# A change to a kernel

A Trainium2 kernel in raw Bass. Each change is traced through the code before it is run; then its result is given, and at the end why.

## The inputs

From the reference program:

~~~python
D_MODEL = 1024
BATCH = 1
SEQ = 512
DEPTH = 2
DEC_BATCH = 8
DEC_SEQ = 8
PAST_LEN = 4096
PAGE_SIZE = 128
D_MIX = D_MODEL
LRU_WIDTH = D_MIX // 4
LRU_BLOCKS = 4
LRU_BLOCK_W = LRU_WIDTH // LRU_BLOCKS
LRU_CONV_W = 4
LRU_C = 8.0
SC_WIDTH = D_MIX // 4
SC_CONV_W = 3
MLA_HEADS = 8
QK_NOPE = 64
QK_ROPE = 32
V_HEAD = (D_MIX - LRU_WIDTH - SC_WIDTH) // MLA_HEADS
Q_LORA = 256
KV_LORA = 128
ROPE_THETA = 10000.0
Q_BLOCK = 128
SM_SCALE = (QK_NOPE + QK_ROPE) ** -0.5
N_IN = 2 * LRU_WIDTH + 3 * SC_WIDTH + Q_LORA + KV_LORA + QK_ROPE
N_GROUPS = 4
EXPERTS_PER_GROUP = 4
N_EXPERTS = N_GROUPS * EXPERTS_PER_GROUP
TOP_K = 2
D_FF_EXPERT = D_MODEL // 4
ALPHA = (2 * DEPTH) ** 0.25
BETA = (8 * DEPTH) ** -0.25
LN_EPS = 1e-5
RMS_EPS = 1e-6
kernel_name = "hymba_rglru_sconv_mla_hmoe_step"
~~~

The reference program's inputs, by name, type and shape:

~~~text
x_prompt: float32 [1, 512, 1024]
x_sample: float32 [8, 8, 1024]
cache_ckv: float32 [2, 320, 128, 128]
cache_krope: float32 [2, 320, 128, 32]
state_lru_h: float32 [2, 8, 256]
state_lru_conv: float32 [2, 8, 3, 256]
state_sconv: float32 [2, 8, 2, 256]
page_table: int32 [8, 32]
w_in: float32 [2, 1024, 1696]
lru_conv_w: float32 [2, 4, 256]
lru_conv_b: float32 [2, 256]
lru_gate_x_w: float32 [2, 4, 64, 64]
lru_gate_x_b: float32 [2, 256]
lru_gate_a_w: float32 [2, 4, 64, 64]
lru_gate_a_b: float32 [2, 256]
lru_lambda: float32 [2, 256]
sc_conv_w: float32 [2, 3, 256]
q_norm_g: float32 [2, 256]
kv_norm_g: float32 [2, 128]
w_uq: float32 [2, 256, 768]
w_uk: float32 [2, 128, 8, 64]
w_uv: float32 [2, 128, 8, 64]
w_out: float32 [2, 1024, 1024]
ln_mix_g: float32 [2, 1024]
ln_mix_b: float32 [2, 1024]
router_group_w: float32 [2, 1024, 4]
router_group_b: float32 [2, 4]
router_expert_w: float32 [2, 1024, 16]
router_expert_b: float32 [2, 16]
w_gate: float32 [2, 16, 1024, 256]
w_up: float32 [2, 16, 1024, 256]
w_down: float32 [2, 16, 256, 1024]
ln_ffn_g: float32 [2, 1024]
ln_ffn_b: float32 [2, 1024]
~~~

## The kernel

This version passes the check below. Parts that the changes do not touch are left out, as marked.

~~~python
from contextlib import ExitStack
import numpy as np
import concourse.bass as bass
from concourse import mybir
F32 = mybir.dt.float32
I32 = mybir.dt.int32
ALU = mybir.AluOpType
ACT = mybir.ActivationFunctionType
AX = mybir.AxisListType.X
P = 128
D = 1024
DEPTH = 2
SEQ = 512
NB = 8
NS = 8
NTOK = SEQ + NB * NS
TILES = 5
HALF = NTOK // 2
KC = D // P
W = 256
NH, NOPE, ROPE, VH = 8, 64, 32, 64
QK = NOPE + ROPE
QL, R = 256, 128
PAST, PAGE = 4096, 128
KEYS_ROW = 8
# ... lines 26 to 28 left out
NE, FF = 16, 256
C = 128
SCALE = QK ** -0.5
# ... lines 32 to 37 stand in the diff
LA = 3 + SEQ + NB * (3 + NS)
LZ = 2 + SEQ + NB * (2 + NS)
LP = 604
# ... lines 41 to 48 stand in the diff
LOADS = [10, 9, 9, 9, 10, 10]
# ... lines 50 to 55 left out
def rows(t):
    return P if t < 4 else NTOK - SEQ
def cols(t):
    return slice(P * t, P * t + rows(t))
# ... lines 60 to 67 left out
    def __init__(self, eng, sem, base=0):
        self.eng, self.sem, self.base, self.n = eng, sem, base, 0
# ... lines 70 to 72 left out
    def settle(self):
        self.eng.wait_ge(self.sem, self.base + self.n)
    def link(self, ins):
        self(ins)
        self.settle()
def build(nc, a, o):
    ctx = ExitStack()
    with ctx:
        def sb(name, shape, dt=F32):
            return ctx.enter_context(nc.sbuf_tensor(name, shape, dt))
        lasting = {}
        for name in ["x_loaded", "table_loaded", "const_loaded", "xs_zeroed", "zero_ready",
                     "dve_start", "layer_end", "layer_go"]:
            lasting[name] = ctx.enter_context(nc.semaphore(name))
        x_loaded, table_loaded, const_loaded = (lasting[n] for n in ["x_loaded", "table_loaded", "const_loaded"])
        xs_zeroed, zero_ready = (lasting[n] for n in ["xs_zeroed", "zero_ready"])
        dve_start, layer_end, layer_go = (lasting[n] for n in ["dve_start", "layer_end", "layer_go"])
# ... lines 90 to 95 stand in the diff
            s = ctx.enter_context(nc.semaphore(name))
            per_layer.append(s)
            return s
        dve_own, act_own = sem("dve_own"), sem("act_own")
        held = sem("held")
        par_loaded, uq_loaded, uk_loaded = sem("par_loaded"), sem("uq_loaded"), sem("uk_loaded")
        gatew_loaded, rout_loaded, kvg_loaded, ln_loaded = sem("gatew_loaded"), sem("rout_loaded"), sem("kvg_loaded"), sem("ln_loaded")
        xt_made, xt_act, xt_dve = sem("xt_made"), sem("xt_act"), sem("xt_dve")
# ... lines 104 to 110 left out
        kn_made, kn_taken, v_made, v_taken, kr_ready = sem("kn_made"), sem("kn_taken"), sem("v_made"), sem("v_taken"), sem("kr_ready")
# ... lines 112 to 118 stand in the diff
        ql_made, ql_taken, qr_ready, q4_loaded = sem("ql_made"), sem("ql_taken"), sem("qr_ready"), sem("q4_loaded")
# ... lines 120 to 126 left out
        olt_made, olt_taken = sem("olt_made"), sem("olt_taken")
# ... lines 128 to 137 stand in the diff
        dn_made, ye_act, ye_dve = sem("dn_made"), sem("ye_act"), sem("ye_dve")
# ... lines 139 to 141 left out
        v_used, out_stored, states_stored = sem("v_used"), sem("out_stored"), sem("states_stored")
# ... lines 143 to 145 left out
        X = sb("X", [P, TILES, D])
        xt_mem = sb("xt_mem", [P, KC * NTOK])
        ring = sb("ring", [P, RING, SLAB])
        catT = sb("catT", [P, KC, NTOK])
# ... lines 150 to 157 left out
        wr = sb("wr", [P, KC, 20])
        par = sb("par", [P, 2, NPAR])
        kvg = sb("kvg", [P, R])
        rbias = sb("rbias", [P, 20])
        const = sb("const", [P, NCONST])
        zero = sb("zero", [P, 256])
        arena = sb("arena", [P, 17800])
        small = sb("small", [P, 64])
        first_row = sb("first_row", [P, 1])
        idx_f = sb("idx_f", [P, NB * CHUNKS])
        idx_i = sb("idx_i", [P, NB * CHUNKS], I32)
        PN = sb("PN", [P, PAIRS * 64])
# ... lines 170 to 175 stand in the diff
        QTp = xt_mem[0:QK, 0:NH * SEQ].rearrange("p (h t) -> p h t", h=NH)
        QTs = xt_mem[0:QK, NH * SEQ:KC * NTOK].rearrange("p (h t) -> p h t", h=NH)
# ... lines 178 to 186 left out
        ident = const[:, C_ID:C_ID + P]
        tri = const[:, C_TRI:C_TRI + P]
        ones = const[:, C_ONE:C_ONE + P]
        mask = const[:, C_MASK:C_MASK + SEQ]
        mask_new = const[:, C_NEW:C_NEW + PAIRS * 64]
# ... lines 192 to 199 stand in the diff
        at = [0]
        def take(n):
            at[0] += n
            assert at[0] <= 17800, at[0]
            return arena[:, at[0] - n:at[0]]
        def v3(ap, k):
            return ap.rearrange("p (a b) -> p a b", a=k)
# ... lines 207 to 227 left out
        kv_at = at[0]
# ... lines 229 to 237 left out
        VV = v3(take(2 * D), 2)
        xe_at = at[0]
        XE = v3(take(2 * D), 2)
        XET = take(2 * D).rearrange("p (b k n) -> p b k n", b=2, k=KC)
        SG = v3(take(2 * 2 * C), 2)
        HT = take(2 * 2 * C).rearrange("p (b k n) -> p b k n", b=2, k=2)
        YE = v3(take(2 * D), 2)
# ... lines 245 to 251 stand in the diff
        MC, RS = small[0:64, 32:33], small[0:64, 33:34]
# ... lines 253 to 259 stand in the diff
        def slot_of(e_half, par_, k):
# ... lines 261 to 285 left out
        def _(sp):
# ... lines 287 to 293 left out
            with sp.Fori(0, DEPTH) as l:
# ... lines 295 to 374 left out
                sp.wait_ge(scattered, l * (16 * 2 * TILES) + 16 * 2 * TILES)
# ... lines 376 to 382 left out
                with sp.Fori(0, 6) as i:
                    moe_step(2 * i + 1, 1)
# ... lines 385 to 390 stand in the diff
# ... lines 391 to 397 left out
                for q in range(2):
                    sp.wait_ge(ye_stored[q], 16 * NE // 2)
# ... lines 400 to 430 left out
        def _(pool):
            pool.memset(zero[:, :], 0.0).then_inc(zero_ready, 1)
            with pool.Fori(0, DEPTH) as l:
                pool.dma_start(table, a["page_table"].partition_broadcast(P)).then_inc(table_loaded, 16)
                def gather(u):
# ... lines 436 to 440 left out
                    pool.indirect_dma_start(out=kv_slot(u), out_offset=None, in_=a["cache"],
                                            in_offset=bass.IndirectOffsetOnAxis(ap=idx_i[:, col:col + 1], axis=0)
# ... lines 443 to 448 left out
# ... lines 449 to 469 stand in the diff
                pool.drain()
                pool.sem_clear(layer_range)
                pool.sem_inc(layer_go, 1)
        @block.scalar
        def _(act):
            with act.Fori(0, DEPTH) as l:
# ... lines 476 to 485 left out
                def xt_copy(n, tiles=range(TILES)):
                    for t in tiles:
                        act.wait_ge(xt_made, 10 * n + 2 * t + 1)
                        act.activation(xT[:, 0:4, cols(t)], v3(PS[:, 4 * n + (2 * t) % 4, :], 4)[:, :, 0:rows(t)], ACT.Copy
                                       ).then_inc(xt_act, 1)
# ... lines 491 to 609 left out
                for n in range(1, HALVES + 1):
# ... lines 611 to 615 left out
                    if n == 1:
                        act.wait_ge(ptn_made, 1)
                        act.activation(PTN, PS[0:64, 7, :], ACT.Copy).then_inc(ptn_taken, 1)
# ... lines 619 to 644 stand in the diff
                def silu(e, q):
                    act.wait_ge(gu_made, e + 1)
                    act.activation(SG[:, q, :], PS[:, 2 + q, 0:2 * C], ACT.Silu).then_inc(silu_ready, 1)
                def ye_copy(e, q, wait_store):
# ... lines 649 to 651 left out
                    act.activation(YE[:, q, 0:512], PS[:, 4 + 2 * q, :], ACT.Copy).then_inc(ye_act, 1)
# ... lines 653 to 670 left out
                with act.If(n_over > 0):
                    with act.Fori(0, n_over) as i:
# ... lines 673 to 675 left out
                        act.activation(SG[:, 0, :], PS[:, 2, 0:2 * C], ACT.Silu).then_inc(ov_act, 1)
                        act.wait_ge(ov_pe, 3 * i + 3)
                        act.wait_ge(ye_stored[0], 16 * NE // 2)
                        act.activation(YE[:, 0, 0:512], PS[:, 4, :], ACT.Copy).then_inc(ov_act, 1)
                norms(1)
                act.drain()
                act.sem_inc(layer_end, 1)
                act.wait_ge(layer_go, l + 1)
        @block.vector
        def _(dve):
# ... lines 686 to 694 stand in the diff
                own = Own(dve, dve_own)
                def xt_copy(n, tiles=range(TILES)):
                    for t in tiles:
                        dve.wait_ge(xt_made, 10 * n + 2 * t + 2)
                        dve.tensor_copy(xT[:, 4:8, cols(t)], v3(PS[:, 4 * n + (2 * t + 1) % 4, :], 4)[:, :, 0:rows(t)]
                                        ).then_inc(xt_dve, 1)
# ... lines 701 to 932 left out
                for q in range(2):
# ... lines 934 to 1074 stand in the diff
                def h_mul(e, q):
                    dve.wait_ge(silu_ready, e + 1)
                    dve.tensor_tensor(HT[:, q, :, :], v3(SG[:, q, :], 2), v3(PS[:, 2 + q, 2 * C:4 * C], 2), ALU.mult).then_inc(h_ready, 1)
# ... lines 1078 to 1100 left out
                with dve.If(n_over > 0):
                    with dve.Fori(0, n_over) as i:
# ... lines 1103 to 1105 left out
                        dve.tensor_tensor(HT[:, 0, :, :], v3(SG[:, 0, :], 2), v3(PS[:, 2, 2 * C:4 * C], 2), ALU.mult).then_inc(ov_dve, 1)
                        dve.wait_ge(ov_pe, 3 * i + 3)
# ... lines 1108 to 1129 stand in the diff
        @block.tensor
        def _(pe):
# ... lines 1132 to 1150 stand in the diff
# ... lines 1151 to 1389 left out
                def values():
# ... lines 1391 to 1393 left out
                    ins.then_inc(yc_made, 1)
# ... lines 1395 to 1446 stand in the diff
                        for i in range(4):
                            ins = pe.transpose(PS[:, half, P * i:P * i + C], src[:, 4 * half + i::KC], ident)
                        if ins_sem is xet_made or half == 1:
# ... lines 1450 to 1524 left out
def _constants():
# ... lines 1526 to 1534 left out
    pos = np.concatenate([np.arange(SEQ), PAST + np.arange(NB * NS) % NS, np.zeros(64)]).astype(np.float32)
    freqs = np.float32(10000.0) ** (-np.arange(16, dtype=np.float32) / np.float32(16))
    ang = pos[:, None] * freqs[None, :]
    both = np.concatenate([np.cos(ang), np.sin(ang)], 1).reshape(TILES, P, 32)
# ... lines 1539 to 1547 stand in the diff
# ... lines 1548 to 1592 left out
    for k, shape in _OUTS:
# ... lines 1594 to 1597 left out
~~~

## The check

Each version is built for the chip and then run in the instruction-level simulator with its race detector on. The run must end, and the outputs must be finite and agree with the reference within bounds. A version can fail by a data race, a semaphore race, a deadlock, NaN or inf, wrong values, a read of memory that it has not written, or a refusal by the build. The simulator fills memory that was never written with NaN and refuses most reads of bytes that still belong to an earlier tile.

## Change 1, to the kernel above

~~~diff
--- before.py
+++ after.py
@@ -32,6 +32,8 @@
 ALPHA = (2 * DEPTH) ** 0.25
 LN_EPS, RMS_EPS = 1e-5, 1e-6
 MORE = (NTOK - 1) // C
+ORDER = [0, 1, 2, 4, 3]
+EARLY = 3
 OVER = 2 * NTOK // (C + 1)
 SLOTS = (NE + OVER) * C
 NEG = -1e30
@@ -41,8 +43,8 @@
 P_CW, P_CB, P_GXB, P_GAB, P_LAM, P_SW, P_QG, P_H0, P_CS, P_SS = 0, 4, 5, 6, 7, 8, 11, 12, 20, 44
 NPAR = 60
 ST_H, ST_C, ST_S, NST = 0, 9, 36, 54
-C_ID, C_TRI, C_ONE, C_MASK, C_NEW, C_CS, C_SEL, C_P16, C_VAL, C_PRI, C_EC, C_GAP, C_IOTA, NCONST = np.cumsum(
-    [0, 128, 128, 128, 512, 256, 160, 8, 1, 5, 4, 16, 16, 16]).tolist()
+C_ID, C_TRI, C_ONE, C_MASK, C_NEW, C_CS, C_SEL, C_P16, C_LIM, C_PRI, C_EC, C_GAP, C_IOTA, NCONST = np.cumsum(
+    [0, 128, 128, 128, 512, 256, 160, 8, 1, 4, 16, 16, 16, 16]).tolist()
 RING = 6
 SLAB = KC * W
 FIRST_E = 12
@@ -90,6 +92,7 @@
         ring_loaded = [ctx.enter_context(nc.semaphore(f"ring_loaded{i}")) for i in range(RING)]
         kv_loaded = [ctx.enter_context(nc.semaphore(f"kv_loaded{i}")) for i in range(KVS)]
         scattered = ctx.enter_context(nc.semaphore("scattered"))
+        scattered2 = ctx.enter_context(nc.semaphore("scattered2"))
         g_loaded = [ctx.enter_context(nc.semaphore(f"g_loaded{i}")) for i in range(4)]
         per_layer = []
         def sem(name):
@@ -112,7 +115,6 @@
         loga_ready, expa_ready, mult2_ready, mult_ready = sem("loga_ready"), sem("expa_ready"), sem("mult2_ready"), sem("mult_ready")
         lam_exp, lam_ln = sem("lam_exp"), sem("lam_ln")
         st_ready, st_made, st_taken = sem("st_ready"), sem("st_made"), sem("st_taken")
-        mixed_ab = sem("mixed_ab")
         s_made, s_taken, nm_ready, p_ready = sem("s_made"), sem("s_taken"), sem("nm_ready"), sem("p_ready")
         pt_made, pt_taken, pv_made, o_ready, ot_made, ot_taken = (
             sem("pt_made"), sem("pt_taken"), sem("pv_made"), sem("o_ready"), sem("ot_made"), sem("ot_taken"))
@@ -128,10 +130,9 @@
         yc_made, yc_act, yc_dve = sem("yc_made"), sem("yc_act"), sem("yc_dve")
         y_made, y_taken = sem("y_made"), sem("y_taken")
         var_ready, std_ready, x_ready = sem("var_ready"), sem("std_ready"), sem("x_ready")
-        rt_made, lg_ready, re_ready, le_ready, ree_ready = (
-            sem("rt_made"), sem("lg_ready"), sem("re_ready"), sem("le_ready"), sem("ree_ready"))
-        m_ready, pos_made, slots_ready = sem("m_ready"), sem("pos_made"), sem("slots_ready")
-        ax_ready = sem("ax_ready")
+        x1_made, x1_taken = sem("x1_made"), sem("x1_taken")
+        rt_made, lg_ready, re_ready = sem("rt_made"), sem("lg_ready"), sem("re_ready")
+        m_ready, pos_made, early_ready, slots_ready = sem("m_ready"), sem("pos_made"), sem("early_ready"), sem("slots_ready")
         xe_loaded = [sem("xe_loaded0"), sem("xe_loaded1")]
         xet_made, xet_act, xet_dve = sem("xet_made"), sem("xet_act"), sem("xet_dve")
         gu_made, silu_ready, h_ready = sem("gu_made"), sem("silu_ready"), sem("h_ready")
@@ -170,6 +171,8 @@
         stat = sb("stat", [P, 48])
         w12 = sb("w12", [P, 2, TILES])
         slot_i = sb("slot_i", [P, 2, TILES], I32)
+        slot_a = sb("slot_a", [P, 2, EARLY], I32)
+        slot_b = sb("slot_b", [P, 2, EARLY], I32)
         over_i = sb("over_i", [1, 1 + OVER], I32)
         PS = ctx.enter_context(nc.psum_tensor("PS", [P, 8, 512], F32))
         xT = xt_mem[:, :].rearrange("p (c t) -> p c t", c=KC)
@@ -192,8 +195,8 @@
         cs = const[:, C_CS:C_CS + 160].rearrange("p (t n) -> p t n", t=TILES)
         sel = const[:, C_SEL:C_SEL + PAGES_CH]
         p16 = const[:, C_P16:C_P16 + 1]
-        valid = const[:, C_VAL:C_VAL + TILES]
-        pri = const[:, C_PRI:C_PRI + 4]
+        limits = const[:, C_LIM:C_LIM + MORE]
+        pri = const[:, C_PRI:C_PRI + NE]
         first_slot = const[:, C_EC:C_EC + NE]
         gap = const[:, C_GAP:C_GAP + NE]
         iota = const[0:1, C_IOTA:C_IOTA + OVER]
@@ -245,7 +248,23 @@
         g_at = at[0]
         take(4 * D)
         G = [v3(arena[:, at_:at_ + 2 * D], 2) for at_ in (g_at, g_at + 2 * D, xe_at, xe_at + 2 * D)]
-        rt = take(1200)
+        rt_at = [g_at]
+        def r_take(n):
+            rt_at[0] += n
+            assert rt_at[0] <= kv_at, rt_at[0]
+            return arena[:, rt_at[0] - n:rt_at[0]]
+        def r5(n):
+            return v3(r_take(TILES * n), TILES)
+        GE, EL, EQ, POSF, DG = r5(4), r5(NE), r5(NE), r5(NE), r5(5)
+        MM = r_take(3 * TILES * NE).rearrange("p (k t e) -> p k t e", k=3, t=TILES)
+        GEA = v3(r_take(EARLY * NE), EARLY)
+        PICK = r_take(2 * TILES * NE)
+        SC = v3(r_take(8 * TILES), 8)
+        SL = v3(r_take(2 * TILES), 2)
+        OTC = v3(r_take(NE * MORE), NE)
+        OT, INC, OB, CUM = r_take(NE + 1), r_take(NE + 1), r_take(NE), r_take(NE)
+        OVF = r_take(1 + OVER)[0:1, :]
+        OVT = PICK[0:1, 0:OVER * NE].rearrange("p (i e) -> p i e", i=OVER)
         SSQ, RST = small[:, 0:10], small[:, 10:20]
         sp8, lam_t = small[:, 20:22], small[:, 22:26]
         MX, NM = small[:, 26:29], small[:, 29:32]
@@ -253,7 +272,7 @@
         BN = sb("BN", [P, 2, 16])
         LSUM = sb("LSUM", [P, 4, NH])
         RL = sb("RL", [P, 4, NH])
-        eps = sb("eps", [P, 2])
+        eps = sb("eps", [P, 3])
         HS = sb("HS", [P, 2, NB])
         xs = nc.dram_tensor("xs", (SLOTS, D), F32, kind="Internal").ap()
         ys = nc.dram_tensor("ys", (SLOTS, D), F32, kind="Internal").ap()
@@ -385,6 +404,8 @@
                     moe_step(2 * i + 2, 0)
                 moe_step(13, 1)
                 moe_step(14, 0, load_x=False, load_gu=False)
+                sp.wait_ge(scattered2, l * (16 * 2 * EARLY) + 16 * 2 * EARLY)
+                sp.sem_inc(held, 1)
                 n_over = sp.value_load(over_i[0:1, 0:1], min_val=0, max_val=OVER)
                 def next_slabs(early, ns):
                     with sp.If((n_over < 1) if early else (n_over > 0)):
@@ -449,21 +470,33 @@
                 pool.wait_ge(states_stored, 1)
                 for u in range(KVS_RING, KV_USES):
                     gather(u)
+                def scatter(idx, p, k, signal, **limit):
+                    t = ORDER[p]
+                    pool.indirect_dma_start(out=xs, out_offset=bass.IndirectOffsetOnAxis(ap=idx[0:rows(t), k, p:p + 1], axis=0),
+                                            in_=X[0:rows(t), t, :], in_offset=None, **limit).then_inc(signal, 16)
+                pool.wait_ge(early_ready, 1)
+                pool.wait_ge(xs_zeroed, 32)
+                pool.wait_ge(x_ready, EARLY)
+                for p in range(EARLY):
+                    for k in range(2):
+                        scatter(slot_a, p, k, scattered, bounds_check=SLOTS - 1, oob_is_err=False)
                 pool.wait_ge(slots_ready, 1)
-                pool.wait_ge(xs_zeroed, 32)
                 pool.wait_ge(x_ready, TILES)
-                for t in range(TILES):
+                for p in range(EARLY, TILES):
                     for k in range(2):
-                        pool.indirect_dma_start(out=xs, out_offset=bass.IndirectOffsetOnAxis(ap=slot_i[0:rows(t), k, t:t + 1], axis=0),
-                                                in_=X[0:rows(t), t, :], in_offset=None).then_inc(scattered, 16)
+                        scatter(slot_i, p, k, scattered)
+                pool.wait_ge(slots_ready, 2)
+                for p in range(EARLY):
+                    for k in range(2):
+                        scatter(slot_b, p, k, scattered2, bounds_check=SLOTS - 1, oob_is_err=False)
                 pool.wait_ge(ov_done, 1)
-                for t in range(TILES):
-                    if t >= 4:
-                        pool.wait_ge(v_used, t - 3)
+                for p, t in enumerate(ORDER):
+                    if p >= 4:
+                        pool.wait_ge(v_used, p - 3)
                     for k in range(2):
-                        pool.indirect_dma_start(out=G[t % 4][0:rows(t), k, :], out_offset=None, in_=ys,
-                                                in_offset=bass.IndirectOffsetOnAxis(ap=slot_i[0:rows(t), k, t:t + 1], axis=0)
-                                                ).then_inc(g_loaded[t % 4], 16)
+                        pool.indirect_dma_start(out=G[p % 4][0:rows(t), k, :], out_offset=None, in_=ys,
+                                                in_offset=bass.IndirectOffsetOnAxis(ap=slot_i[0:rows(t), k, p:p + 1], axis=0)
+                                                ).then_inc(g_loaded[p % 4], 16)
                 pool.wait_ge(x_ready, 2 * TILES)
                 pool.wait_ge(layer_end, l * 4 + 4)
                 pool.sem_inc(held, 1)
@@ -619,26 +652,32 @@
                     if n % 2 == 1:
                         weights(n // 2)
                         o0_copy(n - 1)
-                def norms(n, tiles=range(TILES)):
-                    for t in tiles:
-                        r = rows(t)
-                        act.wait_ge(var_ready, n * TILES + t + 1)
-                        act.activation(BN[0:r, t % 2, 14:15], BN[0:r, t % 2, 13:14], ACT.Sqrt, bias=eps[0:r, 1:2]
+                def norms(n, places=range(TILES)):
+                    for p in places:
+                        r = rows(ORDER[p])
+                        act.wait_ge(var_ready, n * TILES + p + 1)
+                        act.activation(BN[0:r, p % 2, 14:15], BN[0:r, p % 2, 13:14], ACT.Sqrt, bias=eps[0:r, 1 + n:2 + n]
                                        ).then_inc(std_ready, 1)
+                def x1_copy(p):
+                    t = ORDER[p]
+                    for half in range(2):
+                        act.wait_ge(x1_made, 2 * p + half + 1)
+                        act.activation(xT[:, 4 * half:4 * half + 4, cols(t)], v3(PS[:, 4 + 2 * (p % 2) + half, :], 4)[:, :, 0:rows(t)], ACT.Copy
+                                       ).then_inc(x1_taken, 1)
                 norms(0, [0])
                 act.wait_ge(yc_made, 1)
                 act.activation(catT[0:64, 4:8, SEQ:NTOK], v3(PS[0:64, 5, 0:256], 4), ACT.Copy).then_inc(yc_act, 1)
-                norms(0, range(1, 4))
-                xt_copy(1, range(4))
+                norms(0, [1])
+                x1_copy(0)
+                x1_copy(1)
+                norms(0, [2])
+                x1_copy(2)
+                norms(0, [3])
+                x1_copy(3)
                 norms(0, [4])
-                xt_copy(1, [4])
+                x1_copy(4)
                 act.wait_ge(lg_ready, 1)
-                act.activation(rt[:, 100:120], rt[:, 100:120], ACT.Exp).then_inc(re_ready, 1)
-                act.wait_ge(le_ready, 1)
-                act.activation(rt[:, 240:260], rt[:, 240:260], ACT.Exp).then_inc(ree_ready, 1)
-                act.wait_ge(scattered, l * (16 * 2 * TILES) + 16 * 2 * TILES)
-                act.activation(X[:, 0:4, :], X[:, 0:4, :], ACT.Copy, scale=ALPHA)
-                act.activation(X[0:64, 4, :], X[0:64, 4, :], ACT.Copy, scale=ALPHA).then_inc(ax_ready, 1)
+                act.activation(DG, DG, ACT.Exp).then_inc(re_ready, 1)
                 def xet_copy(e, q):
                     act.wait_ge(xet_made, 2 * e + 1)
                     act.activation(XET[:, q, 0:4, :], v3(PS[:, 0, :], 4), ACT.Copy).then_inc(xet_act, 1)
@@ -686,9 +725,10 @@
             dve.memset(PT[64:P, 4, :], 0.0).then_inc(dve_start, 1)
             dve.memset(eps[:, 0:1], RMS_EPS).then_inc(dve_start, 1)
             dve.memset(eps[:, 1:2], LN_EPS).then_inc(dve_start, 1)
+            dve.memset(eps[:, 2:3], LN_EPS / ALPHA ** 2).then_inc(dve_start, 1)
             dve.memset(small[:, :], 1.0).then_inc(dve_start, 1)
             dve.memset(first_row[:, :], 0.0).then_inc(dve_start, 1)
-            dve.wait_ge(dve_start, 5)
+            dve.wait_ge(dve_start, 6)
             dve.wait_ge(const_loaded, 16)
             layer_rows = float(a["cache"].shape[0] // DEPTH)
             with dve.Fori(0, DEPTH) as l:
@@ -934,141 +974,137 @@
                     dve.tensor_copy(OLT.rearrange("p h (j q s) -> p j q h s", j=NB // 2, q=2)[:, :, q],
                                     PS[:, 4, :].rearrange("p (j q h s) -> p j q h s", j=NB // 2, q=2, h=NH)[:, :, q]
                                     ).then_inc(olt_taken, 1)
-                def stats(n, t):
-                    r, v, bn = rows(t), VV[0:rows(t), t % 2, :], BN[0:rows(t), t % 2, :]
+                def stats(p):
+                    r = rows(ORDER[p])
+                    v, bn = VV[0:r, p % 2, :], BN[0:r, p % 2, :]
                     own(dve.bn_stats(bn[:, 0:6], v[:, 0:512]))
                     own.link(dve.bn_stats(bn[:, 6:12], v[:, 512:1024]))
                     dve.bn_aggr(bn[:, 12:14], bn[:, 0:12]).then_inc(var_ready, 1)
-                def inverse(n, t):
-                    bn = BN[0:rows(t), t % 2, :]
-                    dve.wait_ge(std_ready, n * TILES + t + 1)
+                def inverse(n, p):
+                    bn = BN[0:rows(ORDER[p]), p % 2, :]
+                    dve.wait_ge(std_ready, n * TILES + p + 1)
                     own(dve.reciprocal(bn[:, 15:16], bn[:, 14:15]))
-                def gain(n, t):
-                    r, v, bn = rows(t), VV[0:rows(t), t % 2, :], BN[0:rows(t), t % 2, :]
+                def gain(p):
+                    t = ORDER[p]
+                    r = rows(t)
+                    v, bn = VV[0:r, p % 2, :], BN[0:r, p % 2, :]
                     own.link(dve.scalar_tensor_tensor(out=v, in0=v, scalar=bn[:, 12:13], in1=ln_rows[0:r, 0, :], op0=ALU.subtract, op1=ALU.mult))
                     dve.scalar_tensor_tensor(out=X[0:r, t, :], in0=v, scalar=bn[:, 15:16], in1=ln_rows[0:r, 1, :], op0=ALU.mult, op1=ALU.add
                                              ).then_inc(x_ready, 1)
-                def residual(t):
-                    r, b = rows(t), 2 * (t % 2)
-                    dve.wait_ge(y_made, t + 1)
-                    if t >= 2:
-                        dve.wait_ge(x_ready, t - 1)
+                def residual(p):
+                    t = ORDER[p]
+                    r = rows(t)
+                    dve.wait_ge(y_made, p + 1)
+                    if p >= 2:
+                        dve.wait_ge(x_ready, p - 1)
                     if t == 4:
                         for q in range(2):
-                            ins = dve.scalar_tensor_tensor(out=VV[0:64, 0, 512 * q:512 * q + 512], in0=X[0:64, 4, 512 * q:512 * q + 512], scalar=ALPHA,
-                                                           in1=PS[64 * q:64 * q + 64, q, :], op0=ALU.mult, op1=ALU.add)
+                            ins = dve.scalar_tensor_tensor(out=VV[0:64, p % 2, 512 * q:512 * q + 512], in0=X[0:64, 4, 512 * q:512 * q + 512], scalar=ALPHA,
+                                                           in1=PS[64 * q:64 * q + 64, 2, :], op0=ALU.mult, op1=ALU.add)
                         ins.then_inc(y_taken, 1)
-                        dve.wait_ge(y_taken, t + 1)
-                        stats(0, t)
-                        return
-                    dve.scalar_tensor_tensor(out=VV[0:r, t % 2, :], in0=X[0:r, t, :], scalar=ALPHA,
-                                             in1=PS[0:r, b:b + 2, :].rearrange("p a b -> p (a b)"),
-                                             op0=ALU.mult, op1=ALU.add).then_inc(y_taken, 1)
-                    dve.wait_ge(y_taken, t + 1)
-                    stats(0, t)
+                    else:
+                        b = 2 * (t % 2) if p < EARLY else 0
+                        dve.scalar_tensor_tensor(out=VV[0:r, p % 2, :], in0=X[0:r, t, :], scalar=ALPHA,
+                                                 in1=PS[0:r, b:b + 2, :].rearrange("p a b -> p (a b)"),
+                                                 op0=ALU.mult, op1=ALU.add).then_inc(y_taken, 1)
+                    dve.wait_ge(y_taken, p + 1)
+                    stats(p)
                 dve.wait_ge(ln_loaded, 16)
-                for t in range(4):
-                    residual(t)
-                    if t >= 1:
-                        gain(0, t - 1)
-                    if t == 1:
-                        dve.wait_ge(yc_made, 1)
-                        dve.tensor_copy(catT[64:P, 4:8, SEQ:NTOK], v3(PS[0:64, 6, 0:256], 4)).then_inc(yc_dve, 1)
-                    inverse(0, t)
-                gain(0, 3)
-                xt_copy(1, [0, 1])
-                residual(4)
-                xt_copy(1, [2, 3])
-                inverse(0, 4)
-                gain(0, 4)
-                xt_copy(1, [4])
-                def r5(lo, *dims):
-                    n = int(np.prod(dims))
-                    ap = rt[:, lo:lo + TILES * n].rearrange("p (t n) -> p t n", t=TILES)
-                    return ap if len(dims) == 1 else ap.rearrange("p t (g e) -> p t g e", g=dims[0])
-                LG = r5(0, 20)
-                GE, EE = r5(100, 4), r5(240, 4)
-                G1, E1, E2 = r5(120, 4), r5(260, 4), r5(280, 4)
-                TMP, PR = r5(140, 16), r5(220, 4)
-                sc5 = rt[:, 300:380].rearrange("p (k t) -> p k t", k=16)
-                MM = rt[:, 400:640].rearrange("p (k t e) -> p k t e", k=3, t=TILES)
-                CUM = rt[:, 640:640 + 96].rearrange("p (t e) -> p t e", t=TILES + 1)
-                SL = r5(740, 16)
-                NE_, OT, INC, OB = (rt[:, 820 + 16 * k:836 + 16 * k] for k in range(4))
-                T2 = r5(890, 16)
-                OVT = rt[0:1, 980:980 + OVER * NE].rearrange("p (i e) -> p i e", i=OVER)
-                OVF = rt[0:1, 1120:1120 + 1 + OVER]
-                def bc(ap, n):
-                    return ap.unsqueeze(2).to_broadcast([P, TILES, n])
-                def first_of(dst, val, top):
-                    own.link(dve.tensor_tensor(dst, val, bc(top, 4), ALU.is_equal))
-                    own.link(dve.tensor_tensor(PR, dst, pri.unsqueeze(1).to_broadcast([P, TILES, 4]), ALU.mult))
-                    own.link(dve.tensor_reduce(sc5[:, 15, :], PR, AX, ALU.max))
-                    own.link(dve.tensor_tensor(dst, PR, bc(sc5[:, 15, :], 4), ALU.is_equal))
-                dve.wait_ge(rt_made, 1)
-                dve.wait_ge(rout_loaded, 32)
-                own.link(dve.memset(LG[:, 4, :], 0.0))
-                own(dve.tensor_tensor(LG[:, 0:4, :], v3(PS[:, 2, 0:128], 4)[:, :, 0:20],
-                                      rbias[:, :].unsqueeze(1).to_broadcast([P, 4, 20]), ALU.add))
-                own.link(dve.tensor_tensor(LG[0:64, 4, :], PS[0:64, 2, 128:148], rbias[0:64, :], ALU.add))
-                own.link(dve.tensor_reduce(sc5[:, 0, :], LG[:, :, 0:4], AX, ALU.max))
-                dve.tensor_tensor(GE, LG[:, :, 0:4], bc(sc5[:, 0, :], 4), ALU.subtract).then_inc(lg_ready, 1)
-                dve.wait_ge(re_ready, 1)
-                own(dve.tensor_reduce(sc5[:, 1, :], GE, AX, ALU.add))
-                own.link(dve.tensor_reduce(sc5[:, 2, :], GE, AX, ALU.max))
-                own.link(dve.reciprocal(sc5[:, 3, :], sc5[:, 1, :]))
-                own.link(dve.tensor_tensor(sc5[:, 3, :], sc5[:, 3, :], sc5[:, 2, :], ALU.mult))
-                first_of(G1, GE, sc5[:, 2, :])
-                el = LG[:, :, 4:20].rearrange("p t (g e) -> p t g e", g=4)
-                t4 = TMP.rearrange("p t (g e) -> p t g e", g=4)
-                own.link(dve.tensor_tensor(t4, el, G1.unsqueeze(3).to_broadcast([P, TILES, 4, 4]), ALU.mult))
-                own.link(dve.tensor_reduce(EE, t4.rearrange("p t g e -> p t e g"), AX, ALU.add))
-                own.link(dve.tensor_reduce(sc5[:, 4, :], EE, AX, ALU.max))
-                dve.tensor_tensor(EE, EE, bc(sc5[:, 4, :], 4), ALU.subtract).then_inc(le_ready, 1)
-                dve.wait_ge(ree_ready, 1)
-                own.link(dve.tensor_reduce(sc5[:, 5, :], EE, AX, ALU.max))
-                first_of(E1, EE, sc5[:, 5, :])
-                own.link(dve.scalar_tensor_tensor(out=EE, in0=E1, scalar=-2.0, in1=EE, op0=ALU.mult, op1=ALU.add))
-                own.link(dve.tensor_reduce(sc5[:, 6, :], EE, AX, ALU.max))
-                first_of(E2, EE, sc5[:, 6, :])
-                own.link(dve.tensor_tensor(G1, G1, bc(valid, 4), ALU.mult))
-                g4 = G1.unsqueeze(3).to_broadcast([P, TILES, 4, 4])
-                for k, e in enumerate([E1, E2]):
-                    own.link(dve.tensor_tensor(MM[:, k, :, :].rearrange("p t (g e) -> p t g e", g=4), g4,
-                                               e.unsqueeze(2).to_broadcast([P, TILES, 4, 4]), ALU.mult))
-                own(dve.memset(CUM[:, 0, :], 0.0))
-                own.link(dve.tensor_tensor(MM[:, 2, :, :], MM[:, 0, :, :], MM[:, 1, :, :], ALU.add))
-                for t in range(TILES):
-                    own.link(dve.tensor_tensor(CUM[:, t + 1, :], CUM[:, t, :], MM[:, 2, t, :], ALU.add))
-                dve.sem_inc(m_ready, 1)
-                own.link(dve.tensor_tensor(sc5[:, 7, :], sc5[:, 5, :], sc5[:, 6, :], ALU.add))
-                own.link(dve.reciprocal(sc5[:, 7, :], sc5[:, 7, :]))
-                own.link(dve.tensor_tensor(sc5[:, 7, :], sc5[:, 7, :], sc5[:, 3, :], ALU.mult))
-                own(dve.tensor_tensor(w12[:, 0, :], sc5[:, 5, :], sc5[:, 7, :], ALU.mult))
-                own(dve.tensor_tensor(w12[:, 1, :], sc5[:, 6, :], sc5[:, 7, :], ALU.mult))
+                own(dve.memset(OT[:, 0:1], 0.0))
+                def norm_mix(p):
+                    residual(p)
+                    inverse(0, p)
+                    gain(p)
+                norm_mix(0)
+                norm_mix(1)
+                dve.wait_ge(yc_made, 1)
+                dve.tensor_copy(catT[64:P, 4:8, SEQ:NTOK], v3(PS[0:64, 6, 0:256], 4)).then_inc(yc_dve, 1)
+                norm_mix(2)
+                norm_mix(3)
+                def over16(ap, n):
+                    return ap.unsqueeze(2).to_broadcast([P, n, NE])
+                def each(ap, n):
+                    return ap.unsqueeze(1).to_broadcast([P, n, ap.shape[1]])
+                def route(p0, p1):
+                    n = p1 - p0
+                    lg = v3(PS[:, 3, 32 * p0:32 * p1], n)
+                    lg_g, lg_e = lg[:, :, 0:4], lg[:, :, 4:20].rearrange("p t (g e) -> p t g e", g=4)
+                    ge, el, eq = GE[:, p0:p1, :], EL[:, p0:p1, :], EQ[:, p0:p1, :]
+                    g_max, g_top, m1, t1, m2, t2 = (SC[:, k, p0:p1] for k in range(6))
+                    own.link(dve.tensor_reduce(g_max, lg_g, AX, ALU.max))
+                    own.link(dve.tensor_tensor(ge, lg_g, g_max.unsqueeze(2).to_broadcast([P, n, 4]), ALU.is_equal))
+                    own.link(dve.tensor_tensor(ge, ge, each(pri[:, 0:4], n), ALU.mult))
+                    own.link(dve.tensor_reduce(g_top, ge, AX, ALU.max))
+                    own.link(dve.tensor_tensor(ge, ge, g_top.unsqueeze(2).to_broadcast([P, n, 4]), ALU.subtract))
+                    own.link(dve.scalar_tensor_tensor(out=el.rearrange("p t (g e) -> p t g e", g=4), in0=ge.unsqueeze(3).to_broadcast([P, n, 4, 4]),
+                                                      scalar=-NEG, in1=lg_e, op0=ALU.mult, op1=ALU.add))
+                    for k, (m, top) in enumerate([(m1, t1), (m2, t2)]):
+                        mm = MM[:, k, p0:p1, :]
+                        own.link(dve.tensor_reduce(m, el, AX, ALU.max))
+                        own.link(dve.tensor_tensor(eq, el, over16(m, n), ALU.is_equal))
+                        own.link(dve.tensor_tensor(eq, eq, each(pri, n), ALU.mult))
+                        own.link(dve.tensor_reduce(top, eq, AX, ALU.max))
+                        own.link(dve.tensor_tensor(mm, eq, over16(top, n), ALU.is_equal))
+                        if k == 0:
+                            own.link(dve.scalar_tensor_tensor(out=el, in0=mm, scalar=NEG, in1=el, op0=ALU.mult, op1=ALU.add))
+                    dve.tensor_tensor(MM[:, 2, p0:p1, :], MM[:, 0, p0:p1, :], MM[:, 1, p0:p1, :], ALU.add).then_inc(m_ready, 1)
+                    own(dve.tensor_tensor(DG[:, p0:p1, 0:4], lg_g, g_max.unsqueeze(2).to_broadcast([P, n, 4]), ALU.subtract))
+                    own(dve.tensor_tensor(DG[:, p0:p1, 4], m2, m1, ALU.subtract))
+                def pick(dst, places, p0, p1):
+                    n = p1 - p0
+                    both = PICK[:, 0:2 * n * NE].rearrange("p (k t e) -> p k t e", k=2, t=n)
+                    own.link(dve.tensor_tensor(both, MM[:, 0:2, p0:p1, :], places.unsqueeze(1).to_broadcast([P, 2, n, NE]), ALU.mult))
+                    own.link(dve.tensor_reduce(SL[:, :, p0:p1], both, AX, ALU.add))
+                    return dve.tensor_copy(dst, SL[:, :, p0:p1])
+                route(0, EARLY)
+                dve.wait_ge(m_ready, 1)
+                own.link(dve.tensor_tensor(CUM, MM[:, 2, 0, :], MM[:, 2, 1, :], ALU.add))
+                own(dve.tensor_tensor(CUM, CUM, MM[:, 2, 2, :], ALU.add))
+                posf, eq = POSF[:, 0:EARLY, :], EQ[:, 0:EARLY, :]
+                pos = v3(PS[:, 2, 0:EARLY * NE], EARLY)
                 dve.wait_ge(pos_made, 1)
-                POS = v3(PS[:, 3, 0:TILES * NE], TILES)
-                own.link(dve.tensor_copy(NE_, PS[:, 3, 256:256 + NE]))
-                own.link(dve.tensor_scalar(OT, NE_, float(C), None, ALU.is_gt))
-                for k in range(2, MORE + 1):
-                    own.link(dve.scalar_tensor_tensor(out=OT, in0=NE_, scalar=float(C * k), in1=OT, op0=ALU.is_gt, op1=ALU.add))
-                own.link(dve.tensor_tensor_scan(INC, ones[:, 0:NE], OT, 0.0, ALU.mult, ALU.add))
-                own.link(dve.tensor_tensor(OB, INC, OT, ALU.subtract))
-                own.link(dve.scalar_tensor_tensor(out=OB, in0=OB, scalar=float(C), in1=gap, op0=ALU.mult, op1=ALU.add))
-                own.link(dve.tensor_scalar(T2, POS, float(C), None, ALU.is_ge))
-                own.link(dve.tensor_tensor(T2, T2, OB.unsqueeze(1).to_broadcast([P, TILES, NE]), ALU.mult))
-                own.link(dve.tensor_tensor(SL, POS, first_slot.unsqueeze(1).to_broadcast([P, TILES, NE]), ALU.add))
-                own.link(dve.tensor_tensor(SL, SL, T2, ALU.add))
-                for k in range(2):
-                    own.link(dve.tensor_tensor(T2, SL, MM[:, k, :, :], ALU.mult))
-                    own.link(dve.tensor_reduce(sc5[:, 8 + k, :], T2, AX, ALU.add))
-                dve.tensor_copy(slot_i[:, :, :], sc5[:, 8:10, :]).then_inc(slots_ready, 1)
-                own.link(dve.tensor_tensor(OVT, INC[0:1, :].unsqueeze(1).to_broadcast([1, OVER, NE]),
+                own(dve.tensor_tensor(posf, pos, each(first_slot, EARLY), ALU.add))
+                own.link(dve.tensor_scalar(GEA, pos, float(C), None, ALU.is_ge))
+                own.link(dve.scalar_tensor_tensor(out=eq, in0=GEA, scalar=1e6, in1=posf, op0=ALU.mult, op1=ALU.add))
+                pick(slot_a[:, :, :], eq, 0, EARLY).then_inc(early_ready, 1)
+                norm_mix(4)
+                dve.wait_ge(rt_made, 2)
+                route(EARLY, TILES)
+                dve.sem_inc(lg_ready, 1)
+                own.settle()
+                n = TILES - EARLY
+                posf, eq = POSF[:, EARLY:TILES, :], EQ[:, EARLY:TILES, :]
+                pos = v3(PS[:, 2, 64:64 + n * NE], n)
+                dve.wait_ge(pos_made, 2)
+                own(dve.tensor_tensor(posf, pos, each(first_slot, n), ALU.add))
+                own.link(dve.tensor_tensor(OTC, PS[:, 2, 128:128 + NE].unsqueeze(2).to_broadcast([P, NE, MORE]), each(limits, NE), ALU.is_gt))
+                own.link(dve.tensor_reduce(OT[:, 1:NE + 1], OTC, AX, ALU.add))
+                own.link(dve.tensor_tensor_scan(INC, ones[:, 0:NE + 1], OT, 0.0, ALU.mult, ALU.add))
+                own.link(dve.scalar_tensor_tensor(out=OB, in0=INC[:, 0:NE], scalar=float(C), in1=gap, op0=ALU.mult, op1=ALU.add))
+                own.link(dve.scalar_tensor_tensor(out=eq, in0=pos, scalar=float(C), in1=each(OB, n), op0=ALU.is_ge, op1=ALU.mult))
+                own.link(dve.tensor_tensor(posf, posf, eq, ALU.add))
+                pick(slot_i[:, :, EARLY:TILES], posf, EARLY, TILES).then_inc(slots_ready, 1)
+                posf, eq = POSF[:, 0:EARLY, :], EQ[:, 0:EARLY, :]
+                own.link(dve.tensor_tensor(eq, GEA, each(OB, EARLY), ALU.mult))
+                own.link(dve.tensor_tensor(posf, posf, eq, ALU.add))
+                own(pick(slot_i[:, :, 0:EARLY], posf, 0, EARLY))
+                own.link(dve.tensor_scalar(GEA, GEA, -1e6, 1e6, ALU.mult, ALU.add))
+                own.link(dve.tensor_tensor(posf, posf, GEA, ALU.add))
+                own(pick(slot_b[:, :, :], posf, 0, EARLY))
+                own.settle()
+                own.link(dve.tensor_tensor(OVT, INC[0:1, 1:NE + 1].unsqueeze(1).to_broadcast([1, OVER, NE]),
                                            iota.unsqueeze(2).to_broadcast([1, OVER, NE]), ALU.is_le))
                 own.link(dve.tensor_reduce(OVF[:, 1:1 + OVER], OVT, AX, ALU.add))
                 own.link(dve.tensor_scalar(OVF[:, 1:1 + OVER], OVF[:, 1:1 + OVER], float(NE - 1), None, ALU.min))
-                own.link(dve.tensor_copy(OVF[:, 0:1], INC[0:1, NE - 1:NE]))
+                own.link(dve.tensor_copy(OVF[:, 0:1], INC[0:1, NE:NE + 1]))
                 dve.tensor_copy(over_i[:, :], OVF).then_inc(slots_ready, 1)
+                dve.wait_ge(re_ready, 1)
+                g_sum, w_all = SC[:, 6, :], SC[:, 7, :]
+                own.link(dve.tensor_reduce(g_sum, DG[:, :, 0:4], AX, ALU.add))
+                own.link(dve.scalar_tensor_tensor(out=w_all, in0=DG[:, :, 4], scalar=1.0, in1=g_sum, op0=ALU.add, op1=ALU.mult))
+                own.link(dve.tensor_scalar(w_all, w_all, ALPHA, None, ALU.mult))
+                own.link(dve.reciprocal(w12[:, 0, :], w_all))
+                own.link(dve.tensor_tensor(w12[:, 1, :], w12[:, 0, :], DG[:, :, 4], ALU.mult))
                 def xet_copy(e, q):
                     dve.wait_ge(xet_made, 2 * e + 2)
                     dve.tensor_copy(XET[:, q, 4:8, :], v3(PS[:, 1, :], 4)).then_inc(xet_dve, 1)
@@ -1108,22 +1144,21 @@
                         dve.wait_ge(ye_stored[0], 16 * NE // 2)
                         dve.tensor_copy(YE[:, 0, 512:1024], PS[:, 5, :]).then_inc(ov_dve, 1)
                 dve.wait_ge(ln_loaded, 32)
-                dve.wait_ge(ax_ready, 1)
-                for t in range(TILES):
-                    r, q = rows(t), t % 2
-                    if t >= 2:
-                        dve.wait_ge(x_ready, TILES + t - 1)
-                    dve.wait_ge(g_loaded[t % 4], l * (64 if t % 4 == 0 else 32) + (64 if t == 4 else 32))
-                    own.link(dve.scalar_tensor_tensor(out=VV[0:r, q, :], in0=G[t % 4][0:r, 0, :], scalar=w12[0:r, 0, t:t + 1],
+                for p, t in enumerate(ORDER):
+                    r, q = rows(t), p % 2
+                    if p >= 2:
+                        dve.wait_ge(x_ready, TILES + p - 1)
+                    dve.wait_ge(g_loaded[p % 4], l * (64 if p % 4 == 0 else 32) + (64 if p == 4 else 32))
+                    own.link(dve.scalar_tensor_tensor(out=VV[0:r, q, :], in0=G[p % 4][0:r, 0, :], scalar=w12[0:r, 0, p:p + 1],
                                                       in1=X[0:r, t, :], op0=ALU.mult, op1=ALU.add))
-                    dve.scalar_tensor_tensor(out=VV[0:r, q, :], in0=G[t % 4][0:r, 1, :], scalar=w12[0:r, 1, t:t + 1],
+                    dve.scalar_tensor_tensor(out=VV[0:r, q, :], in0=G[p % 4][0:r, 1, :], scalar=w12[0:r, 1, p:p + 1],
                                              in1=VV[0:r, q, :], op0=ALU.mult, op1=ALU.add).then_inc(v_used, 1)
-                    dve.wait_ge(v_used, t + 1)
-                    stats(1, t)
-                    if t >= 1:
-                        gain(1, t - 1)
-                    inverse(1, t)
-                gain(1, TILES - 1)
+                    dve.wait_ge(v_used, p + 1)
+                    stats(p)
+                    if p >= 1:
+                        gain(p - 1)
+                    inverse(1, p)
+                gain(TILES - 1)
                 dve.drain()
                 dve.sem_inc(layer_end, 1)
                 dve.wait_ge(layer_go, l + 1)
@@ -1132,19 +1167,27 @@
             pe.wait_ge(const_loaded, 16)
             pe.wait_ge(x_loaded, 32)
             with pe.Fori(0, DEPTH) as l:
-                def turn_x(n, tiles=range(TILES)):
-                    for t in tiles:
+                def turn_x():
+                    for t in range(TILES):
                         r = rows(t)
-                        if n == 1:
-                            pe.wait_ge(x_ready, t + 1)
                         for half in range(2):
                             k = 2 * t + half
                             if k >= 4:
-                                pe.wait_ge((xt_act, xt_dve)[half], TILES * n + (k - 4) // 2 + 1)
+                                pe.wait_ge((xt_act, xt_dve)[half], (k - 4) // 2 + 1)
                             for i in range(4):
-                                ins = pe.transpose(PS[:, 4 * n + k % 4, P * i:P * i + r], X[0:r, t, 4 * half + i::KC], ident[0:r, 0:r])
+                                ins = pe.transpose(PS[:, k % 4, P * i:P * i + r], X[0:r, t, 4 * half + i::KC], ident[0:r, 0:r])
                             ins.then_inc(xt_made, 1)
-                turn_x(0)
+                def turn_x1(p):
+                    t = ORDER[p]
+                    r = rows(t)
+                    pe.wait_ge(x_ready, p + 1)
+                    if p >= 2:
+                        pe.wait_ge(x1_taken, 2 * p - 2)
+                    for half in range(2):
+                        for i in range(4):
+                            ins = pe.transpose(PS[:, 4 + 2 * (p % 2) + half, P * i:P * i + r], X[0:r, t, 4 * half + i::KC], ident[0:r, 0:r])
+                        ins.then_inc(x1_made, 1)
+                turn_x()
                 pe.wait_ge(xt_act, TILES)
                 pe.wait_ge(xt_dve, TILES)
                 pe.wait_ge(ring_loaded[0], loaded(l, 0, 0))
@@ -1395,52 +1438,74 @@
                 for s in range(4, 6):
                     pe.wait_ge(ring_loaded[s], loaded(l, s, 1))
                 pe.wait_ge(wo_loaded, 32)
-                def mix_out(t):
-                    if t >= 2:
-                        pe.wait_ge(y_taken, t - 1)
+                def mix_out(p, quarters=range(4)):
+                    t = ORDER[p]
+                    if p >= 2:
+                        pe.wait_ge(y_taken, p - 1)
                     if t == 4:
                         for n in range(2):
                             for c in range(KC):
                                 for q in range(2):
-                                    ins = pe.matmul(PS[64 * q:64 * q + 64, q, 256 * n:256 * n + 256], catT[:, c, cols(t)],
+                                    ins = pe.matmul(PS[64 * q:64 * q + 64, 2, 256 * n:256 * n + 256], catT[:, c, cols(t)],
                                                     v3(w_outs[2 * q + n], KC)[:, c, :], start=(c == 0), stop=(c == KC - 1))
                         ins.then_inc(y_made, 1)
                         return
-                    for n in range(4):
+                    b = 2 * (t % 2) if p < EARLY else 0
+                    for n in quarters:
                         for c in range(KC):
-                            ins = pe.matmul(PS[0:rows(t), 2 * (t % 2) + n // 2, 256 * (n % 2):256 * (n % 2) + 256], catT[:, c, cols(t)],
+                            ins = pe.matmul(PS[0:rows(t), b + n // 2, 256 * (n % 2):256 * (n % 2) + 256], catT[:, c, cols(t)],
                                             v3(w_outs[n], KC)[:, c, :], start=(c == 0), stop=(c == KC - 1))
-                    ins.then_inc(y_made, 1)
-                def logits(t):
-                    pe.wait_ge(xt_act, TILES + t + 1)
-                    pe.wait_ge(xt_dve, TILES + t + 1)
+                    if n == 3:
+                        ins.then_inc(y_made, 1)
+                def logits(p):
+                    t = ORDER[p]
+                    pe.wait_ge(x1_taken, 2 * p + 2)
+                    lg = PS[:, 3, 32 * p:32 * p + 20]
+                    pe.matmul(lg[0:rows(t), :], ones[0:1, 0:rows(t)], rbias[0:1, :], start=True, stop=False)
                     for c in range(KC):
-                        ins = pe.matmul(PS[0:rows(t), 2, 32 * t:32 * t + 20], xT[:, c, cols(t)], wr[:, c, :], start=(c == 0), stop=(c == KC - 1))
+                        ins = pe.matmul(lg[0:rows(t), :], xT[:, c, cols(t)], wr[:, c, :], start=False, stop=(c == KC - 1))
+                    return ins
+                def places(p0, p1, at_):
+                    n = p1 - p0
+                    out = PS[:, 2, at_:at_ + n * NE]
+                    pe.matmul(out, tri, MM[:, 2, p0:p1, :], start=True, stop=True, skip_group_check=True)
+                    for p in range(p0, p1 - 1):
+                        r, m = rows(ORDER[p]), p1 - 1 - p
+                        ins = pe.matmul(v3(out[:, (p + 1 - p0) * NE:], m), ones[0:r, :], MM[0:r, 2, p, :].unsqueeze(1).to_broadcast([r, m, NE]),
+                                        start=False, stop=True, skip_group_check=True)
                     return ins
                 mix_out(0)
                 turn_ol()
                 mix_out(1)
                 values()
                 mix_out(2)
-                mix_out(3)
                 pe.wait_ge(yc_act, 1)
                 pe.wait_ge(yc_dve, 1)
-                turn_x(1, [0, 1])
-                mix_out(4)
-                turn_x(1, [2, 3])
+                turn_x1(0)
+                turn_x1(1)
+                mix_out(3)
+                turn_x1(2)
                 pe.wait_ge(rout_loaded, 32)
-                pe.wait_ge(y_taken, TILES)
-                for t in range(4):
-                    logits(t)
-                turn_x(1, [4])
-                ins = logits(4)
+                for p in range(EARLY):
+                    ins = logits(p)
                 ins.then_inc(rt_made, 1)
+                mix_out(4, [0, 1])
                 pe.wait_ge(m_ready, 1)
-                MM2 = rt[:, 400 + 2 * TILES * NE:400 + 3 * TILES * NE]
-                pe.matmul(PS[:, 3, 0:TILES * NE], tri, MM2, start=True, stop=False)
-                pe.matmul(PS[:, 3, 0:TILES * NE], ones, rt[:, 640:640 + TILES * NE], start=False, stop=True)
-                pe.matmul(PS[:, 3, 256:256 + NE], ones, rt[:, 640 + TILES * NE:640 + (TILES + 1) * NE], start=True, stop=True
-                          ).then_inc(pos_made, 1)
+                pe.wait_ge(y_taken, 4)
+                places(0, EARLY, 0).then_inc(pos_made, 1)
+                mix_out(4, [2, 3])
+                turn_x1(3)
+                logits(3)
+                turn_x1(4)
+                logits(4).then_inc(rt_made, 1)
+                pe.wait_ge(m_ready, 2)
+                places(EARLY, TILES, 64)
+                pe.matmul(PS[:, 2, 64:64 + 2 * NE].rearrange("p (t e) -> p t e", t=2), ones, CUM.unsqueeze(1).to_broadcast([P, 2, NE]),
+                          start=False, stop=True, skip_group_check=True)
+                count = PS[:, 2, 128:128 + NE]
+                pe.matmul(count, ones, CUM, start=True, stop=False)
+                pe.matmul(count, ones[0:64, :], MM[0:64, 2, 3, :], start=False, stop=False)
+                pe.matmul(count, ones, MM[:, 2, 4, :], start=False, stop=True).then_inc(pos_made, 1)
                 pe.wait_ge(slots_ready, 2)
                 def turn_e(src, ins_sem):
                     for half in range(2):
@@ -1539,9 +1604,9 @@
     c[:, C_CS:C_CS + 160] = both.transpose(1, 0, 2).reshape(P, 160)
     c[:, C_SEL:C_SEL + PAGES_CH] = p[:, None] // ROWS_PAGE == np.arange(PAGES_CH)[None]
     c[:, C_P16] = p % ROWS_PAGE
-    c[:, C_VAL:C_VAL + 5] = (np.arange(5)[None] * P + p[:, None]) < NTOK
-    c[:, C_PRI:C_PRI + 4] = [4, 3, 2, 1]
+    c[:, C_LIM:C_LIM + MORE] = C * np.arange(1, MORE + 1)
     e = np.arange(NE)
+    c[:, C_PRI:C_PRI + NE] = NE - e
     c[:, C_EC:C_EC + NE] = e * C
     c[:, C_GAP:C_GAP + NE] = (NE - 1) * C - e * C
     c[:, C_IOTA:C_IOTA + NE] = e
~~~

### Trace

1. The diff in order.
- Constants: `ORDER = [0, 1, 2, 4, 3]`, `EARLY = 3`; `C_VAL` gives way to `C_LIM` (4 wide), and `C_PRI` grows to 16.
- Semaphores: `scattered2`, `x1_made`, `x1_taken` and `early_ready` are new; `mixed_ab`, `le_ready`, `ree_ready` and `ax_ready` go.
- Buffers: `slot_a`, `slot_b`; routing scratch moves within the arena to `g_at`; `eps` gets a third column.
- SP: waits for `scattered2` before the overflow count is loaded.
- Pool: early scatters, late scatters, then overflow scatters; the gathers follow `ORDER`.
- ACT: `x1_copy` from banks 4 to 7, one Exp over `DG`, and no X scaling.
- DVE: `norm_mix`, `route`, `pick`, new weights, final norm by place.
- PE: `turn_x1`, `mix_out` by place, `logits` in bank 3, `places` in bank 2.
- `_constants`: fills `C_LIM` and `C_PRI`.

2. Constants. MORE = 575//128 = 4 and OVER = 1152//129 = 8. The offset list has 14 entries for 14 names: P16 has 1, LIM 4, PRI 16, EC 16, GAP 16, IOTA 16. `OVT` needs 8*16 = 128 floats and `PICK` has 2*5*16 = 160. Both fit.

3. Do the weights and the norm still agree with the reference? Leaving X unscaled and dividing the expert weights by ALPHA scales the whole sum by 1/ALPHA. Normalising it with `LN_EPS / ALPHA ** 2` then gives the same result. `w12[0]` becomes 1/(ALPHA * g_sum * (1+e)), and `w12[1]` is that times e. The top group's exponential is 1, so the algebra holds. `dve_start` has six increments in the printed block and the wait is 6.

4. Scatter counts. Early scatters give 3*2 = 6 DMAs and late ones 2*2 = 4, so `scattered` rises by 160 per layer, which is SP's 16*2*5. `scattered2` rises by 96 and SP waits for 96 more per layer. In `slot_a` a position at or above C becomes about 1e6 and fails the bounds check; in `slot_b` the positions below C do. The two sets are complementary.

5. Half tile t=4 sits at place 3. Rows 64..127 of its logits are stale values in bank 3 from `mix_out(1)`, whose output covered all 128 rows and both banks 2 and 3. Does that contaminate the counts? `places` uses `ones[0:r]` and `MM[0:r...]` with r=64 when carrying place 3 to place 4, and the total uses `MM[0:64, 2, 3, :]`. Within the tile `tri` carries only earlier rows to later rows, so rows 64 and up reach only discarded rows. This closes.

6. PE banks. `mix_out(0)` uses banks 0-1, `mix_out(1)` 2-3, and `mix_out(2)` 0-1 after `y_taken` 1. `mix_out(3)` uses bank 2 after `y_taken` 2, and `mix_out(4)` uses 0-1 after `y_taken` 3. `logits(0..2)` write bank 3 at columns 0, 32 and 64; residual(1) has left it by `y_taken` 2. `places(0, EARLY, 0)` writes bank 2 after `y_taken` 4. Its first matmul clears the bank's bits and later ones accumulate on columns 16:48 and 32:48, matching the Trainium skill's PSUM page on zero regions. The writer side is ordered.

7. Who tells DVE that the early logits are complete? PE does `for p in range(EARLY): ins = logits(p)` and then `ins.then_inc(rt_made, 1)`. The removed block held `dve.wait_ge(rt_made, 1)`. The new DVE sequence is `norm_mix(3)`, function definitions, `route(0, EARLY)`, then `dve.wait_ge(m_ready, 1)`. The only printed wait on that semaphore is `dve.wait_ge(rt_made, 2)`, after `norm_mix(4)`. Inside `route`, the first instruction is `own.link(dve.tensor_reduce(g_max, lg_g, AX, ALU.max))` on `PS[:, 3, 0:96]`, and `link` waits only on `dve_own` afterwards.

8. Could another wait imply the logits? `norm_mix(3)` waits for `y_made` 4, set by `mix_out(3)`, which PE issues before `turn_x1(2)` and before all logits. It also waits for `std_ready` 4. ACT sends that after `x1_copy(2)`, which waited for `x1_made` 6, the last increment of `turn_x1(2)`; the logits follow it on PE. Indeed `logits(2)` waits for `x1_taken` 6, from the same ACT copy that precedes `norms(0, [3])`. `x_ready` 4 is DVE's own. So nothing orders `logits(0..2)` before the first `route` reads. The removed `rout_loaded` wait on DVE is harmless, since `rbias` is now read by PE, which waits for `rout_loaded` 32.

9. First-trip consequence. After `std_ready` 4, DVE runs one reciprocal and two 1024-wide operations and then reads bank 3. PE meanwhile runs three groups of 9 small matmuls. The matmuls may finish first in time, but no semaphore edge states it. The bytes overlap exactly: columns 0:20, 32:52 and 64:84 of bank 3. The skill's PSUM page requires a guard by bank and quadrant for an engine reading where TensorE writes.

10. Another spot in the same bank: `route(0, 3)` increments `m_ready` before `DG[:, p0:p1, 0:4]` is computed from `lg_g` in bank 3. PE passes `m_ready` 1, and `logits(3)` needs only `x1_taken` 8, which rests on `x_ready` 4, already given before `route`. The write to columns 96:116 is thus unordered with that read of the bank. The columns differ, so this is a bank conflict at most; step 7 is the plainer fault.

11. Remaining progress. ACT runs norms 0, the `catT` copy, norms 1, copies 0 and 1, norms 2, copy 2, norms 3, copy 3, norms 4, copy 4, the norms fed by DVE's `var_ready` and the copies each by an earlier PE item. DVE supplies `m_ready` 1 whether or not the logits are ready. No cycle appears. Overflow scatter reads of X precede SP's count load; how `ov_done` follows lies in left-out lines.

12. Weighing. The missing `rt_made` 1 wait leaves a read and write of identical PSUM bytes unordered on every schedule. A detector that follows semaphore edges should report it in the first layer, before wrong values could be compared. Forecast: a data race between PE's early logits and DVE's first routing reduction.

Verdict before the run: it fails with a data race (chance of passing: 4 in 100).

### Result

The version failed with a data race.

~~~text
PsumBankConflict: PSUM bank conflict (core 0): DVE READ(PS) and the earlier PE WRITE(PS) both use PSUM bank 3, partitions 0-31, and nothing orders them: the earlier instruction is PE instruction #1509 and engine DVE is only synchronized with PE instructions through #1486.
Prior Instruction I-4346 :  PE Matmult out=[dt.float32@PS_set+1600:[[4096, 128], [1, 20]]] in=[dt.float32@wr_set+60:[[160, 128], [1, 20]], dt.float32@xt_mem_set+1984:[[4608, 128], [1, 128]]] start_tensor_calc=False stop_tensor_calc=False tile_size=(128, 128) tile_position=(0, 0) 
Current Instruction I-2109 : DVE TensorReduce out=[dt.float32@arena_set+9949:[[17800, 128], [1, 3]]] in=[dt.float32@PS_set+1536:[[4096, 128], [32, 3], [1, 4]]] op=AluOpType.max axis=AxisListType.X  update:S[dve_own]++1
Prior Instruction Traceback:
  File 
~~~

## Trying a fix

Steps 7 and 8: DVE TensorReduce I-2109 reads bank 3 unordered after Matmult I-4346, PE #1509, known only through #1486. It needs `rt_made` 1. The same slip: step 10's `DG` read follows `m_ready`, and `lg_ready` precedes the settle of `DG`.

~~~diff
--- before.py
+++ after.py
@@ -1033,4 +1033,5 @@
                     g_max, g_top, m1, t1, m2, t2 = (SC[:, k, p0:p1] for k in range(6))
                     own.link(dve.tensor_reduce(g_max, lg_g, AX, ALU.max))
+                    own(dve.tensor_tensor(DG[:, p0:p1, 0:4], lg_g, g_max.unsqueeze(2).to_broadcast([P, n, 4]), ALU.subtract))
                     own.link(dve.tensor_tensor(ge, lg_g, g_max.unsqueeze(2).to_broadcast([P, n, 4]), ALU.is_equal))
                     own.link(dve.tensor_tensor(ge, ge, each(pri[:, 0:4], n), ALU.mult))
@@ -1049,5 +1050,4 @@
                             own.link(dve.scalar_tensor_tensor(out=el, in0=mm, scalar=NEG, in1=el, op0=ALU.mult, op1=ALU.add))
                     dve.tensor_tensor(MM[:, 2, p0:p1, :], MM[:, 0, p0:p1, :], MM[:, 1, p0:p1, :], ALU.add).then_inc(m_ready, 1)
-                    own(dve.tensor_tensor(DG[:, p0:p1, 0:4], lg_g, g_max.unsqueeze(2).to_broadcast([P, n, 4]), ALU.subtract))
                     own(dve.tensor_tensor(DG[:, p0:p1, 4], m2, m1, ALU.subtract))
                 def pick(dst, places, p0, p1):
@@ -1057,4 +1057,5 @@
                     own.link(dve.tensor_reduce(SL[:, :, p0:p1], both, AX, ALU.add))
                     return dve.tensor_copy(dst, SL[:, :, p0:p1])
+                dve.wait_ge(rt_made, 1)
                 route(0, EARLY)
                 dve.wait_ge(m_ready, 1)
@@ -1071,6 +1072,6 @@
                 dve.wait_ge(rt_made, 2)
                 route(EARLY, TILES)
+                own.settle()
                 dve.sem_inc(lg_ready, 1)
-                own.settle()
                 n = TILES - EARLY
                 posf, eq = POSF[:, EARLY:TILES, :], EQ[:, EARLY:TILES, :]
~~~

The wait places all three early logits before the first reduction. Every bank 3 read of `route` now completes before `m_ready`, so `logits(3)` cannot meet one, and ACT reads a settled `DG`. PE reaches `rt_made` 1 needing only `y_taken` 2, `x_ready` 3 and `x1_taken` 6, all given earlier, so no cycle forms. The remaining risk is a hidden race over `xs`, `X` or reused arena bytes whose other users are left out. A pass is more likely than not. Chance of passing: 72 in 100.

The patched version passed the check.

The pass confirms that the patched version is ordered in the simulator; it was not run on a chip. The patch cures the fault. This pass proves none of the added wait, the moved `DG` subtraction and the `lg_ready` swap alone. The forecast's "needing only" is false: PE also waits for `yc_act` 1, `yc_dve` 1 and `rout_loaded` 32. The patch gives up the overlap of PE's `m_ready` work with that subtraction. The forecast's remaining risk was a guess at left-out lines.

## Why change 1 failed

The deciding rule is the Trainium skill's PSUM page, which asks for a semaphore guard by bank and quadrant between TensorE writes and another engine's reads. Before the change, `dve.wait_ge(rt_made, 1)` stood ahead of DVE's routing reads and gave that guard.

On a chip, DVE could read incomplete logits, or collide with the matmul, which that page describes as an error with wrong reads. Chip behaviour was not run.

The trace in hindsight. Step 7 decided it, and step 8 correctly ruled out an indirect order through `std_ready`.

Step 10's second fault, `DG` still reading bank 3 while `logits(3)` may write it, was not reached by the failing run. In the patched version the read comes right after `g_max` and is settled before `m_ready` rises.

The trace missed one hazard. `route` ends with unsettled `own` writes to `DG`, yet `dve.sem_inc(lg_ready, 1)` preceded `own.settle()`, so ACT's Exp could start early. The patched version swaps the two lines; that failure was not run.

The note on `ov_done` in step 11 rested on left-out lines.

To carry over. When a routing stage is split into early and late parts, check that each part's first PSUM read is ordered after the matmuls that feed it, by a wait of its own or by one that implies it, that each signal letting another engine reuse a bank follows the completion of the last read of it, and that each signal to another engine follows the completion of the writes it announces.
